# A change to a kernel

A Trainium2 kernel in Tile. Each change is traced through the code before it is run; then its result is given, and at the end why.

## The inputs

From the reference program:

~~~python
D_MODEL = 1024
BATCH = 1
SEQ = 2048
DEPTH = 1
HEAD_DIM = 64
RWKV_HEADS = 8
RWKV_WIDTH = RWKV_HEADS * HEAD_DIM
DECAY_LORA = 32
AAA_LORA = 32
ATTN_HEADS = 8
ATTN_WIDTH = ATTN_HEADS * HEAD_DIM
MIX_WIDTH = RWKV_WIDTH + ATTN_WIDTH
Q_RANK = 256
KV_RANK = 128
IDX_HEADS = 4
IDX_DIM = 64
TOPK_MAX = 256
Q_BLOCK = 128
NORM_EPS = 1e-6
LN_EPS = 1e-5
GN_EPS = 64e-5
SHIFT_SIZES = [RWKV_WIDTH, RWKV_WIDTH, RWKV_WIDTH, DECAY_LORA, AAA_LORA]
SHIFT_COLS = sum(SHIFT_SIZES)
IN_SIZES = [SHIFT_COLS, RWKV_WIDTH, Q_RANK, KV_RANK, IDX_DIM, IDX_HEADS, ATTN_WIDTH]
IN_COLS = sum(IN_SIZES)
SHIFT_SPLITS = np.cumsum(SHIFT_SIZES)[:-1].tolist()
IN_SPLITS = np.cumsum(IN_SIZES)[:-1].tolist()
kernel_name = "hymba_rwkv7_dsa_hybrid"
_drawn_inputs = setup_inputs
def setup_inputs(seed: int = 0) -> dict:
    key = jax.random.key(seed)
    ks = jax.random.split(key, 24)
    L = DEPTH
    f32 = jnp.float32
    nrm = lambda k, shape, scale: scale * jax.random.normal(k, shape, f32)
    gain = lambda k, shape: 1.0 + 0.05 * jax.random.normal(k, shape, f32)
    hd = (L, RWKV_HEADS, HEAD_DIM)
    return {
        "x": nrm(ks[0], (BATCH, SEQ, D_MODEL), 1.0),
        "norm_g": gain(ks[1], (L, D_MODEL)),
        "w_in": nrm(ks[2], (L, D_MODEL, IN_COLS), D_MODEL ** -0.5),
        "mu_shift": jax.random.uniform(ks[3], (L, SHIFT_COLS), f32),
        "w0": jax.random.uniform(ks[4], (L, RWKV_WIDTH), f32, -2.0, 2.0),
        "w_up": nrm(ks[5], (L, DECAY_LORA, RWKV_WIDTH), 0.5 * DECAY_LORA ** -0.5),
        "a0": nrm(ks[6], (L, RWKV_WIDTH), 0.5),
        "a_up": nrm(ks[7], (L, AAA_LORA, RWKV_WIDTH), 0.5 * AAA_LORA ** -0.5),
        "k_k": 0.85 + 0.05 * jax.random.normal(ks[8], hd, f32),
        "k_a": gain(ks[9], hd),
        "r_k": nrm(ks[10], hd, 0.1),
        "gn_g": gain(ks[11], hd),
        "gn_b": nrm(ks[12], hd, 0.02),
        "q_norm_g": gain(ks[13], (L, Q_RANK)),
        "kv_norm_g": gain(ks[14], (L, KV_RANK)),
        "w_uq": nrm(ks[15], (L, Q_RANK, ATTN_WIDTH), Q_RANK ** -0.5),
        "w_uk": nrm(ks[16], (L, ATTN_HEADS, KV_RANK, HEAD_DIM), KV_RANK ** -0.5),
        "w_uv": nrm(ks[17], (L, ATTN_HEADS, KV_RANK, HEAD_DIM), KV_RANK ** -0.5),
        "w_qidx": nrm(ks[18], (L, Q_RANK, IDX_HEADS * IDX_DIM), Q_RANK ** -0.5),
        "kidx_g": gain(ks[19], (L, IDX_DIM)),
        "kidx_b": nrm(ks[20], (L, IDX_DIM), 0.02),
        "w_out": nrm(ks[21], (L, MIX_WIDTH, D_MODEL), MIX_WIDTH ** -0.5),
        "final_g": gain(ks[22], (D_MODEL,)),
    }
def setup_inputs(seed=0):
    import zlib
    import numpy as np
    out = dict(_drawn_inputs(seed))
    spreads = {}
    factors = {'k_k': 200.0,
     'gn_g': 9.408,
     'gn_b': 24.479,
     'q_norm_g': 6.994,
     'kv_norm_g': 8.0,
     'kidx_g': 7.665,
     'kidx_b': 8.0,
     'w_up': 2.828,
     'k_a': 2.845,
     'r_k': 2.78}
    for name, (base, spread) in spreads.items():
        noise = np.random.default_rng([zlib.crc32(name.encode()), seed]).standard_normal(out[name].shape)
        drawn = base * np.exp(spread * noise) if base else spread * noise
        out[name] = __import__('jax').numpy.asarray(drawn.astype(out[name].dtype))
    for name, factor in factors.items():
        out[name] = (out[name] * factor).astype(out[name].dtype)
    return out
~~~

## The kernel

This version passes the check below. Parts that the changes do not touch are left out, as marked.

~~~python
from contextlib import ExitStack, contextmanager
import concourse.bass as bass
import concourse.tile as tile
from concourse import mybir
from concourse._compat import with_exitstack
F32 = mybir.dt.float32
F32R = mybir.dt.float32r
BF16 = mybir.dt.bfloat16
I32 = mybir.dt.int32
U16 = mybir.dt.uint16
F16 = mybir.dt.float16
AF = mybir.ActivationFunctionType
OP = mybir.AluOpType
AX = mybir.AxisListType
PSUM = bass.MemoryType.PSUM
T = 2048
D = 1024
NB = 16
NG = 4
KD = 8
HD = 64
NP = 4
TOPK = 256.0
BIG = 2.0 ** 100
STEPS = 12
LOW = -3.0e38
DEC = 0.6065306597126334
C_R, C_K, C_V, C_WD, C_GR, C_QD, C_KV, C_KI, C_WI, C_GA = (
    0, 512, 1024, 1536, 1600, 2112, 2368, 2496, 2560, 2564)
@with_exitstack
def kernel_body(ctx: ExitStack, tc: tile.TileContext, x, norm_g, w_in, mu_shift, w0, w_up, a0, a_up,
# ... lines 32 to 34 left out
    V, S, G, PE = nc.vector, nc.scalar, nc.gpsimd, nc.tensor
    dma = nc.sync.dma_start
    uid = [0]
    def nm(s):
        uid[0] += 1
        return f"{s}_{uid[0]}"
    consts = ctx.enter_context(tc.tile_pool(name="consts", bufs=1))
    def const(shape, dt, name):
        return consts.tile(shape, dt, name=name, tag=name)
    def dram(shape, dt, name):
        return tc.dram_tile(shape, dt, name=name)
# ... lines 46 to 59 left out
    def on_act(b):
        return b % 2 == 0
# ... lines 62 to 77 left out
    def colvec(ap, n, name):
        t = const([128, n], F32, name)
        dma(t, ap.rearrange("(n p) -> p n", p=128))
        return t
    def vectors():
        mu_r = colvec(mu_shift[0, 0:1536], 12, "mu_r")
        om_r = const([128, 12], F32, "om_r")
        V.tensor_scalar(om_r, mu_r, -1.0, 1.0, op0=OP.mult, op1=OP.add)
        mu_w = const([128, 1], F32, "mu_w")
        for s in range(2):
            dma(mu_w[s * 64:(s + 1) * 64], mu_shift[0, 1536:1600].rearrange("(p o) -> p o", o=1))
        om_w = const([128, 1], F32, "om_w")
        V.tensor_scalar(om_w, mu_w, -1.0, 1.0, op0=OP.mult, op1=OP.add)
        w0c = colvec(w0[0], 4, "w0c")
        a0c = colvec(a0[0], 4, "a0c")
        kkc = colvec(k_k[0].rearrange("h d -> (h d)"), 4, "kkc")
        kac = colvec(k_a[0].rearrange("h d -> (h d)"), 4, "kac")
        oka = const([128, 4], F32, "oka")
        V.tensor_scalar(oka, kac, -1.0, 1.0, op0=OP.mult, op1=OP.add)
        qgc = colvec(q_norm_g[0], 2, "qgc")
        kvgc = colvec(kv_norm_g[0], 1, "kvgc")
        kig = const([128, 1], F32, "kig")
        kib = const([128, 1], F32, "kib")
        for s in range(2):
            dma(kig[s * 64:(s + 1) * 64], kidx_g[0].rearrange("(p o) -> p o", o=1))
            dma(kib[s * 64:(s + 1) * 64], kidx_b[0].rearrange("(p o) -> p o", o=1))
        rkc = colvec(r_k[0].rearrange("h d -> (h d)"), 4, "rkc")
        gng = colvec(gn_g[0].rearrange("h d -> (h d)"), 4, "gng")
        gnb = colvec(gn_b[0].rearrange("h d -> (h d)"), 4, "gnb")
        return dict(mu_r=mu_r, om_r=om_r, mu_w=mu_w, om_w=om_w, w0c=w0c, a0c=a0c, kkc=kkc, kac=kac, oka=oka, qgc=qgc, kvgc=kvgc, kig=kig, kib=kib, rkc=rkc, gng=gng, gnb=gnb)
    def rpow(out_ap, in_ap):
        G.tensor_tensor(out_ap, in_ap, mhalf[:in_ap.shape[0], :in_ap.shape[-1]], op=OP.pow)
    def f32(ap):
        return ap.bitcast(F32)
    @contextmanager
    def later(n=1):
        old = tc.cur_priority
        tc.cur_priority = old + n * 1000000
        yield
        tc.cur_priority = old
    def pools(stack, name, side):
        return (stack.enter_context(tc.tile_pool(name=name, bufs=1, side=side, reuse_waits="tile")),
                stack.enter_context(tc.tile_pool(name=name + "p", bufs=1, side=side, space=PSUM, reuse_waits="tile")))
    with ExitStack() as left, ExitStack() as right:
        env = dict(locals())
        with ExitStack() as sl:
            env["ps_"], env["pss"] = pools(sl, "pS", "left")
            with ExitStack() as sr:
                env["pa"], env["ps"] = pools(sr, "pX", "right")
                phase_as(env)
            sr = ExitStack()
            env["pr"], env["psr"] = pools(sr, "pR", "right")
            phase_r(env)
            sr.close()
        env["pa"], env["ps"] = pools(left, "pT", "left")
        with later(2):
            behind = phase_t(env)
        env["pa"], env["ps"] = pools(right, "pW", "right")
        V.tensor_reduce(any_bad, bad, axis=AX.X, op=OP.max)
        rows = env["ps"].tile([128, 512], F32, name="rows", tag="po", bufs=3)
        PE.matmul(rows[0:1, 0:1], any_bad, ones1, start=True, stop=True)
        V.tensor_scalar(flag, rows[0:1, 0:1], 0.5, None, op0=OP.is_gt)
        with later(3):
            phase_w(env, behind)
    redo = nc.values_load(flag, min_val=0, max_val=1)
    with tc.If(redo > 0):
        again(env)
    if dbg:
        for n in dbg:
            v = locals().get(n)
            for i, t in enumerate(v if isinstance(v, list) else [v]):
                if t is None:
                    continue
                if t.dtype == F32R:
                    t = f32(t)
                o = nc.dram_tensor(f"dbg_{n}_{i}", list(t.shape), t.dtype, kind="ExternalOutput").ap()
                dma(o, t)
class NS:
    def __init__(self, d):
        self.__dict__.update(d)
def picker(e, tls, KI, wi_a, wi_s, fast, spare=None):
    tc, dma, V, S, G, PE, f32, nm = e.tc, e.dma, e.V, e.S, e.G, e.PE, e.f32, e.nm
# ... lines 160 to 179 left out
    def queries(j):
# ... lines 181 to 187 left out
        for hp in range(2):
            pq = e.pss.tile([128, 2, 256], F32, name=nm("lg"), tag="lg", bufs=2)
            for h in range(2):
                for k in range(2):
                    wh = wqh[:, k, 2 * hp + h].rearrange("p a b -> p (a b)")
                    wl = wql[:, k, 2 * hp + h].rearrange("p a b -> p (a b)")
                    PE.matmul(pq[:, h], wh, cq[0][:, k], start=k == 0, stop=False)
                    PE.matmul(pq[:, h], wh, cq[1][:, k], start=False, stop=False)
                    PE.matmul(pq[:, h], wl, cq[0][:, k], start=False, stop=k == 1)
            sl = slice(2 * hp, 2 * hp + 2)
            S.activation(qh[:, sl], pq, AF.Copy)
            V.tensor_tensor(ql[:, sl], pq, f32(qh)[:, sl], op=OP.subtract)
        return qh, ql
    def scores(b, qh, ql):
# ... lines 202 to 204 left out
        for c0 in range(0, n, 512):
            w = min(512, n - c0)
            wp = max(w, 256)
            for h in range(4):
                lg = e.pss.tile([128, 512], F32, name=nm("lg"), tag="lg", bufs=2)
                PE.matmul(lg[:, :wp], qh[:, h, q0:q0 + 128], KI[:, c0:c0 + wp], start=True, stop=False)
                PE.matmul(lg[:, :wp], ql[:, h, q0:q0 + 128], KI[:, c0:c0 + wp], start=False, stop=True)
                rl = tls([128, 512], F32, "rl", 2)
                S.activation(rl[:, :w], lg[:, :w], AF.Relu, scale=wi_a[:, b, h:h + 1])
# ... lines 214 to 224 left out
    def setup_fast():
        for i in range(STEPS + 1):
            V.memset(halves[:, i:i + 1], 0.5 ** (i + 1))
        V.memset(powers[:, 0:1], -1.0)
        V.memset(powers[:, 1:3], -2.0 / 3.0)
        for i in range(8):
            V.memset(iota8[:, i:i + 1], i + 1.0)
    def quick(b, xs, on_act):
        n = (b + 1) * 128
        TE = G if on_act else V
# ... lines 235 to 243 left out
        def col(i, w=1):
            return st[:, i:i + w]
# ... lines 246 to 301 left out
    def exact(b, xs, on_act):
# ... lines 303 to 316 left out
        def col(i):
            return st[:, i:i + 1]
# ... lines 319 to 335 left out
        def rejected(cnt0, thr, res):
            c = st[:, cnt0:cnt0 + 16]
            if on_act:
                V.tensor_scalar(c, c, float(n), 0.5, op0=OP.add, op1=OP.mult)
            V.scalar_tensor_tensor(c, c, thr, c, op0=OP.is_lt, op1=OP.mult)
            V.tensor_reduce(col(res), c, axis=AX.X, op=OP.max)
# ... lines 342 to 359 left out
        V.memset(col(42), 0.0)
        for i, c0 in enumerate(range(0, n, 512)):
            w = min(512, n - c0)
            xc = xs[:, c0:c0 + w]
# ... lines 364 to 374 left out
    def choose(js):
        for j in js:
            qh, ql = queries(j)
            for b in (2 * j, 2 * j + 1):
                xs = scores(b, qh, ql)
                with e.later():
                    (quick if fast else exact)(b, xs, e.on_act(b))
                yield
    def setup():
        setup_s()
        if fast:
            setup_fast()
    return setup, choose
def again(env):
    e = NS(env)
    with ExitStack() as st:
        e.ps_, e.pss = e.pools(st, "pS", "left")
        def tls(shape, dt, tag, bufs=1):
            return e.ps_.tile(shape, dt, name=e.nm(tag), tag=tag, bufs=bufs)
        KI = tls([128, T], F32R, "KI")
        e.G.dma_start(KI, e.d_ki)
        wi = tls([128, 2, NB, 4], F32, "wi")
        e.dma(wi, e.d_wi)
        setup, choose = picker(e, tls, KI, wi[:, 0], wi[:, 1], False)
        setup()
        for _ in choose(range(7, 0, -1)):
            pass
    with ExitStack() as st:
        env["pa"], env["ps"] = e.pools(st, "pT", "left")
        phase_t(env)
    with ExitStack() as st:
        env["pa"], env["ps"] = e.pools(st, "pW", "right")
        phase_w(env)
def phase_as(env):
    e = NS(env)
    nc, tc, pa, ps, dma, V, S, G, PE, f32, rpow, nm = (
        e.nc, e.tc, e.pa, e.ps, e.dma, e.V, e.S, e.G, e.PE, e.f32, e.rpow, e.nm)
    ident = e.ident
    def tl(shape, dt, tag, bufs=1):
        return pa.tile(shape, dt, name=nm(tag), tag=tag, bufs=bufs)
    def pst(shape, tag, bufs=1):
        return ps.tile(shape, F32, name=nm(tag), tag=tag, bufs=bufs)
    def t2(dt=F32):
        return tl([128, 512], dt, "t2", 6)
    def tls(shape, dt, tag, bufs=1):
        return e.ps_.tile(shape, dt, name=nm(tag), tag=tag, bufs=bufs)
    gb = tl([128, D], F32, "gb")
    dma(gb, bass.AP(tensor=e.norm_g.tensor, offset=e.norm_g.offset, ap=[[0, 128], [1, D]]))
    KI = tls([128, T], F32R, "KI")
# ... lines 424 to 426 left out
    def spare(b):
        if b not in spares:
            spares[b] = tl([128, D], F32, "xt", 2)
        return spares[b]
# ... lines 431 to 434 left out
    def lora_weights():
        raw = tl([128, KD, 128], F32, "wraw", 1).rearrange("p a b -> p (a b)").rearrange("p (a b) -> p a b", a=2)
        V.memset(raw, 0.0)
        for s in (0, 64):
            dma(raw[s:s + 32, 0, :], e.w_up[0])
            dma(raw[s + 32:s + 64, 1, :], e.a_up[0])
        S.activation(w2s, raw, AF.Copy)
        V.tensor_tensor(w2s[64:128], raw[64:128], f32(w2s)[64:128], op=OP.subtract)
    def load_w(cols, pad=False, raw=None):
        if raw is None:
            raw = tl([128, KD, 128], F32, "wraw", 1)
        src = e.w_in[0].rearrange("(k p) c -> p k c", p=128)
        if pad:
            G.memset(raw, 0.0)
        for t0, s0, w in cols:
            dma(raw[:, :, t0:t0 + w], src[:, :, s0:s0 + w])
        wh = tl([128, KD, 128], F32R, "wh", 3)
        wl = tl([128, KD, 128], F32R, "wl", 3)
        S.activation(wh, raw, AF.Copy)
        V.tensor_tensor(wl, raw, f32(wh), op=OP.subtract)
        return wh, wl
    XH, XL = {}, {}
    def x_group(g):
        xh = tl([128, KD, 512], F32R, "xh", 2)
        xl = tl([128, KD, 512], F32R, "xl", 2)
        XH[g], XL[g] = xh, xl
        for tb in range(4 * g, 4 * g + 4):
            xt = tls([128, T], F32, "xs", 2)[:, :D] if tb % 4 >= 2 else tl([128, D], F32, "xt", 2)
            dma(xt, e.x[0, tb * 128:(tb + 1) * 128, :])
            st = tl([128, 4], F32, "xst", 4)
            tcol = slice((tb % 4) * 128, (tb % 4) * 128 + 128)
            S.activation(xl[:, :, tcol], xt.rearrange("p (k c) -> p k c", k=KD), AF.Square, accum_out=st[:, 0:1])
            V.tensor_scalar(st[:, 1:2], st[:, 0:1], 1.0 / D, 1e-6, op0=OP.mult, op1=OP.add)
            rpow(st[:, 2:3], st[:, 1:2])
            V.scalar_tensor_tensor(xt, xt, st[:, 2:3], gb, op0=OP.mult, op1=OP.mult)
            for hf in range(2):
                pt = pst([128, 4, 128], "tr", 2)
                for k in range(4):
                    kk = hf * 4 + k
                    PE.transpose(pt[:, k], xt[:, kk * 128:(kk + 1) * 128], ident)
                sl = (slice(None), slice(hf * 4, hf * 4 + 4), slice((tb % 4) * 128, (tb % 4) * 128 + 128))
                S.activation(xh[sl], pt, AF.Copy)
                V.tensor_tensor(xl[sl], pt, f32(xh)[sl], op=OP.subtract)
        if g >= 2:
            dma(e.d_x[g - 2][0], f32(xh))
            dma(e.d_x[g - 2][1], f32(xl))
    def x_again(g):
        XH[g] = tl([128, KD, 512], F32R, "xh", 2)
        XL[g] = tl([128, KD, 512], F32R, "xl", 2)
        G.dma_start(XH[g], e.d_x[g - 2][0])
        G.dma_start(XL[g], e.d_x[g - 2][1])
    def proj(w, g):
        wh, wl = w
        pm = pst([128, 512], "pm", 3)
        for k in range(KD):
            PE.matmul(pm, wh[:, k], XH[g][:, k], start=k == 0, stop=False)
            PE.matmul(pm, wh[:, k], XL[g][:, k], start=False, stop=False)
            PE.matmul(pm, wl[:, k], XH[g][:, k], start=False, stop=k == KD - 1)
        return pm
    def shift(pm, blk, mu, om):
        m1 = tl([128, 513], F32, "m1", 1)
        G.tensor_copy(m1[:, 0:1], carry[:, blk:blk + 1])
        S.activation(m1[:, 1:513], pm, AF.Copy, scale=mu)
        xs = t2()
        V.scalar_tensor_tensor(xs, pm, om, m1[:, 0:512], op0=OP.mult, op1=OP.add)
        G.tensor_copy(carry[:, blk:blk + 1], m1[:, 512:513])
        return xs
    def row_rsqrt(sqs, ncol, scale, eps, floor=None):
        sm = pst([128, 512], "sm", 1)
        rhs = e.ones1 if ncol == 1 else e.ones2
        for tb in range(4):
            for i, sq in enumerate(sqs):
                PE.matmul(sm[:, tb * ncol:(tb + 1) * ncol], sq[:, tb * 128:(tb + 1) * 128], rhs,
                          start=i == 0, stop=i == len(sqs) - 1)
        ss = tl([128, 16], F32, "ss", 2)
        n = 4 * ncol
        if floor is None:
            V.tensor_scalar(ss[:, :n], sm[:, :n], scale, eps, op0=OP.mult, op1=OP.add)
        else:
            V.tensor_scalar(ss[:, :n], sm[:, :n], floor, None, op0=OP.max)
        rs = tl([128, 16], F32, "rs", 2)
        rpow(rs[:, :n], ss[:, :n])
        return rs
    def row_spread(rs, ncol):
        pb = pst([128, 512], "tr", 2)
        w = 128 // ncol
        if ncol == 2:
            rx = t2()
            V.tensor_copy(rx.rearrange("p (a b) -> p a b", b=w), rs[:, :8, None].to_broadcast([128, 8, w]))
        for tb in range(4):
            src = rs[:, tb:tb + 1].to_broadcast([128, 128]) if ncol == 1 else rx[:, tb * 128:tb * 128 + 128]
            PE.transpose(pb[:, tb * 128:(tb + 1) * 128], src, ident)
        return pb
    def split(t, h, l):
        S.activation(h, t, AF.Copy)
        V.tensor_tensor(l, t, f32(h), op=OP.subtract)
    def split_store(t, dst, sl):
        h = t2(F32R)
        l = t2(F32R)
        split(t, h, l)
        dma(dst[0][sl], f32(h))
        dma(dst[1][sl], f32(l))
    uq = {}
    def query_weights():
        raw = tls([128, 2, 512], F32, "eq", 1)
        dma(raw, e.w_uq[0].rearrange("(k p) c -> p k c", p=128))
        for i in range(2):
            uq[i] = tls([128, 2, 512], F32R, "x16", 2)
        S.activation(uq[0], raw, AF.Copy, scale=0.125)
        V.scalar_tensor_tensor(uq[1], raw, 0.125, f32(uq[0]), op0=OP.mult, op1=OP.subtract)
    def index_proj(g, ws):
        t = t2()
        S.activation(t[0:68], proj(ws[0], g)[0:68], AF.Copy)
        qr, sqs = [], []
        for j in range(2):
            pm = proj(ws[1 + j], g)
            qr.append(t2())
            S.activation(qr[j], pm, AF.Copy)
        return t, qr
    def index_group(g, t, qr):
        sqs = []
        for j in range(2):
            sqs.append(t2())
            S.activation(sqs[j], qr[j], AF.Square)
        rsq = row_rsqrt(sqs, 1, 1.0 / 256, 1e-6)
        pt = pst([128, 4, 64], "tr", 2)
        for k in range(4):
            PE.transpose(pt[:, k], t[0:64, k * 128:(k + 1) * 128], ident[0:64, 0:64])
        kn = t2().rearrange("p (a b c) -> p a b c", a=4, b=2)
        st = tl([128, 4, 6], F32, "bst", 2)
        mv = tl([128, 4, 2], F32, "bmv", 2)
        rs = tl([128, 4], F32, "brs", 2)
        for k in range(4):
            V.bn_stats(st[:, k], pt[:, k])
            V.bn_aggr(mv[:, k], st[:, k])
        ve = tl([128, 4], F32, "bve", 2)
        V.tensor_scalar(ve, mv[:, :, 1], 1e-5, None, op0=OP.add)
        rpow(rs, ve)
        for k in range(4):
            V.tensor_scalar(kn[:, k], pt[:, k][:, None, :].to_broadcast([128, 2, 64]),
                            mv[:, k, 0:1], rs[:, k:k + 1], op0=OP.subtract, op1=OP.mult)
        pk = pst([128, 512], "tr", 2)
        for k in range(4):
            PE.transpose(pk[:, k * 128:(k + 1) * 128], kn[:, k].rearrange("p a b -> p (a b)"), ident)
        kf = t2()
        V.tensor_scalar(kf, pk, e.kig, e.kib, op0=OP.mult, op1=OP.add)
        sl = slice(g * 512, g * 512 + 512)
        S.activation(KI[:, sl], kf, AF.Copy)
        V.tensor_tensor(KI[64:128, sl], kf[64:128], f32(KI)[64:128, sl], op=OP.subtract)
        pt = pst([128, 4, 4], "sm", 1)
        for k in range(4):
            PE.transpose(pt[:, k], t[64:68, k * 128:(k + 1) * 128], ident[64:68, 64:68])
        S.activation(wi_a[:, 4 * g:4 * g + 4], pt, AF.Abs, scale=0.5)
        S.activation(wi_s[:, 4 * g:4 * g + 4], pt, AF.Sign)
        pb = row_spread(rsq, 1)
        ch = tls([128, 2, 512], F32R, "qh")
        cl = tls([128, 2, 512], F32R, "ql")
        for j in range(2):
            V.scalar_tensor_tensor(qr[j], qr[j], e.qgc[:, j:j + 1], pb, op0=OP.mult, op1=OP.mult)
            split(qr[j], ch[:, j], cl[:, j])
        dma(e.d_cq[0][:, :, sl], f32(ch))
        dma(e.d_cq[1][:, :, sl], f32(cl))
        for p in range(NP):
            pq = pst([128, 512], "pm", 3)
            cs = slice(p * 128, p * 128 + 128)
            for j in range(2):
                PE.matmul(pq, uq[0][:, j, cs], ch[:, j], start=j == 0, stop=False)
                PE.matmul(pq, uq[0][:, j, cs], cl[:, j], start=False, stop=False)
                PE.matmul(pq, uq[1][:, j, cs], ch[:, j], start=False, stop=j == 1)
            split_store(pq, e.d_q, (slice(None), p, sl))
    def lora(pm, g):
        xs = shift(pm, 12, e.mu_w, e.om_w)
        for r0 in (0, 64):
            S.activation(xs[r0:r0 + 32], xs[r0:r0 + 32], AF.Tanh)
        wh = tl([128, 512], F32R, "lh", 1)
        wl = tl([128, 512], F32R, "ll", 1)
        S.activation(wh, xs, AF.Copy)
        V.tensor_tensor(wl, xs, f32(wh), op=OP.subtract)
        def part(p, which, bias, dst):
            def finish():
                pl = pst([128, 512], "tr", 2)
                sl = slice(p * 128, p * 128 + 128)
                PE.matmul(pl, w2s[:, which, sl], wh, start=True, stop=False)
                PE.matmul(pl, w2s[:, which, sl], wl, start=False, stop=True)
                at = t2()
                S.activation(at, pl, AF.Sigmoid, bias=bias[:, p:p + 1])
                dma(dst[p][:, g * 512:g * 512 + 512], at)
            return finish
        return [part(p, *x) for p in range(NP) for x in ((1, e.a0c, e.d_a), (0, e.w0c, e.d_sw))]
    ukv = {}
    def latent_weights():
        raw = tl([128, KD, 128], F32, "wraw", 1).rearrange("p a b -> p (a b)").rearrange("p (a b) -> p a b", a=2)
        dma(raw[:, 0].rearrange("p (h d) -> p h d", h=8), e.w_uk[0].rearrange("h r d -> r h d"))
        dma(raw[:, 1].rearrange("p (h d) -> p h d", h=8), e.w_uv[0].rearrange("h r d -> r h d"))
        for i, n in enumerate(("wh", "wl")):
            ukv[i] = tl([128, KD, 128], F32R, n, 3).rearrange("p a b -> p (a b)").rearrange("p (a b) -> p a b", a=2)
        split(raw, ukv[0], ukv[1])
    def latent(pm, g):
        t = t2()
        S.activation(t, pm, AF.Copy)
        sq = t2()
        S.activation(sq, t, AF.Square)
        rs = row_rsqrt([sq], 1, 1.0 / 128, 1e-6)
        parts = []
        wh, wl = ukv[0], ukv[1]
        def norm():
            pb = row_spread(rs, 1)
            V.scalar_tensor_tensor(t, t, e.kvgc, pb, op0=OP.mult, op1=OP.mult)
            parts.extend((t2(F32R), t2(F32R)))
            split(t, *parts)
        def keys_of(p):
            def job():
                h, l = parts
                pk = pst([128, 512], "tr", 2)
                ws = slice(p * 128, p * 128 + 128)
                PE.matmul(pk, wh[:, 0, ws], h, start=True, stop=False)
                PE.matmul(pk, wh[:, 0, ws], l, start=False, stop=False)
                PE.matmul(pk, wl[:, 0, ws], h, start=False, stop=True)
                split_store(pk, e.d_kt, (slice(None), p, slice(g * 512, g * 512 + 512)))
            return job
        def values_of(k):
            def job():
                h, l = parts
                pv = pst([128, 512], "tr", 2)
                ts = slice(k * 128, k * 128 + 128)
                PE.matmul(pv, h[:, ts], wh[:, 1], start=True, stop=False)
                PE.matmul(pv, l[:, ts], wh[:, 1], start=False, stop=False)
                PE.matmul(pv, h[:, ts], wl[:, 1], start=False, stop=True)
                v = t2()
                V.tensor_copy(v, pv)
                dma(e.d_vt[:, 4 * g + k], v.rearrange("p (a b) -> p a b", a=NP))
            return job
        return [norm] + [f(i) for i in range(4) for f in (keys_of, values_of)]
    def keys(p):
        def job(pm, g):
            gsl = slice(g * 512, g * 512 + 512)
            ks = shift(pm, 4 + p, e.mu_r[:, 4 + p:5 + p], e.om_r[:, 4 + p:5 + p])
            dma(e.d_k[p][:, gsl], ks)
            sq = t2()
            S.activation(sq, ks, AF.Square, scale=e.kkc[:, p:p + 1])
            rs = row_rsqrt([sq], 2, None, None, floor=1e-24)
            def finish():
                pb = row_spread(rs, 2)
                kk = t2()
                V.scalar_tensor_tensor(kk, ks, e.kkc[:, p:p + 1], pb, op0=OP.mult, op1=OP.mult)
                dma(e.d_kk[p][:, gsl], kk)
            return finish
        return job
    def shifted(p, blk, dst):
        def job(pm, g):
            xs = shift(pm, blk + p, e.mu_r[:, blk + p:blk + p + 1], e.om_r[:, blk + p:blk + p + 1])
            dma(dst[p][:, g * 512:g * 512 + 512], xs)
        return job
    def gate(p, dst):
        def job(pm, g):
            sg = t2()
            S.activation(sg, pm, AF.Silu)
            dma(dst[p][:, g * 512:g * 512 + 512], sg)
        return job
    jobs = dict(kv=([(0, C_KV, 128)], latent), lora=([(0, C_WD, 64), (64, C_WD, 64)], lora))
    for p in range(NP):
        c = p * 128
        jobs.update({f"r{p}": ([(0, C_R + c, 128)], shifted(p, 0, e.d_r)), f"gr{p}": ([(0, C_GR + c, 128)], gate(p, e.d_gr)),
                     f"k{p}": ([(0, C_K + c, 128)], keys(p)), f"v{p}": ([(0, C_V + c, 128)], shifted(p, 8, e.d_v)),
                     f"ga{p}": ([(0, C_GA + c, 128)], gate(p, e.d_ga))})
    def visit(gs, rounds, nxt=()):
        late = []
        for i, names in enumerate(rounds):
            some = [(load_w(jobs[n][0]), jobs[n][1]) for n in names.split()]
            if "kv" in names.split():
                latent_weights()
            for gi, g in enumerate(gs):
                for w, job in some:
                    pm = proj(w, g)
                    for _ in range(2):
                        if late:
                            late.pop(0)()
                    f = job(pm, g)
                    if f:
                        late += f if isinstance(f, list) else [f]
                if i == len(rounds) - 1:
                    while late:
                        late.pop(0)()
                    if nxt:
                        x_again(nxt[gi])
            yield
    def index_weights():
        raws = tls([128, 2, KD, 128], F32, "xm", 1)
        ws = [load_w([(0, C_KI, 64), (64, C_WI, 4)], pad=True)]
        if not hasattr(e, "kig"):
            e.__dict__.update(e.vectors())
            env.update(e.__dict__)
        return ws + [load_w([(0, C_QD + j * 128, 128)], raw=raws[:, j]) for j in range(2)]
    def mix(*gens):
        while next(gens[0], gens) is not gens:
            for x in gens[1:]:
                next(x, None)
    order = (2, 3, 0, 1)
    x_group(2)
    ws = index_weights()
    query_weights()
    x_group(3)
    for i, g in enumerate(order):
        t, qr = index_proj(g, ws)
        index_group(g, t, qr)
        if i < 2:
            x_group(order[i + 2])
    lora_weights()
    stored = dma(e.d_ki, f32(KI))
    with tc.issue_after(stored.ins):
        dma(e.d_wo, e.w_out[0].rearrange("(m p) d -> p m d", p=128))
    dma(e.d_wi, wi)
    setup_s()
    shares = choose((7, 6, 5, 4, 3, 1, 2))
    for _ in range(2):
        next(shares)
    mix(visit((0, 1), ["r0 gr0 k0", "lora v0 ga0", "kv r1", "gr1 k1", "v1 ga1", "r2 gr2", "k2 v2", "ga2 r3", "gr3 k3",
                       "v3 ga3"], (2, 3)), shares)
    mix(visit((2, 3), ["r0 gr0 k0", "lora v0 ga0", "kv r1", "gr1 k1", "v1 ga1", "r2 gr2", "k2 v2", "ga2 r3 gr3",
                       "k3 v3 ga3"]), shares)
    for _ in shares:
        pass
def phase_r(env):
    e = NS(env)
    nc, tc, pa, ps, dma, V, S, G, PE, f32, rpow, nm, ident = (
        e.nc, e.tc, e.pr, e.psr, e.dma, e.V, e.S, e.G, e.PE, e.f32, e.rpow, e.nm, e.ident)
    C = 64
    NC = 4
    W = 2 * C
    NU = 2 * NC
    HALF = (slice(0, 64), slice(64, 128))
    Q = [slice(32 * q, 32 * q + 32) for q in range(4)]
    ORDER = mybir.DependencyInfo(mybir.DependencyClass.NoSync, mybir.DependencyReason.DATA)
    def tl(shape, dt, tag, bufs=1):
        return pa.tile(shape, dt, name=nm(tag), tag=tag, bufs=bufs)
    def pst(shape, tag, bufs=1):
        return ps.tile(shape, F32, name=nm(tag), tag=tag, bufs=bufs)
    restart = tl([128, NC, C], F32, "restart")
    V.memset(restart, 1.0)
    V.memset(restart[:, :, 0:1], 0.0)
    mask = tl([128, 2, 2, C], F32, "mask")
    V.memset(mask, 1.0)
    for i in range(2):
        V.memset(mask[HALF[i], i, 0], -1.0)
        V.memset(mask[64 * i:64 * i + 32, i, 0, 32:64], 1.0)
        for hs in HALF:
            for m, op in ((0, OP.is_gt), (1, OP.is_ge)):
                G.affine_select(mask[hs, i, m], mask[hs, i, m], pattern=[[1, C]], base=0, channel_multiplier=-1,
                                compare_op=op, fill=0.0)
    hsum = tl([128, 2, 64], F32, "hsum")
    V.memset(hsum, 0.0)
    for h in range(2):
        V.memset(hsum[HALF[h], h], 1.0)
    SB = []
    for j in range(2):
        SB.append(tl([128, 2, 2, 2, 64], F32, f"S{j}"))
        G.memset(SB[j], 0.0)
    fl = lambda t: t.rearrange("p a b -> p (a b)")
    def prep(tq, i, eC, scaled_after):
        sl = slice(tq * W, tq * W + W)
        u = NS(dict(ps=(i, 2 + i), sl=sl, i=i))
        ld = tl([128, 5, NC, C], F32, "ld", 2)
        u.vt = tl([128, 2, C + W], F32, "vt", 4)
        dma(ld.rearrange("p q (g o) c -> p q g (o c)", g=2),
            e.d_rw.rearrange("p q (g i) t -> p q g i t", i=2)[:, :, :, i, sl])
        v = e.d_v4.rearrange("p (g i) t -> p g i t", i=2)[:, :, i]
        if tq:
            dma(u.vt, v[:, :, tq * W - C:tq * W + W])
        else:
            dma(u.vt[:, :, C:], v[:, :, sl])
        if not tq:
            G.memset(u.vt[:, :, 0:C], 0.0)
        sw, kk, a, r, k = (ld[:, n] for n in range(5))
        u.r = r
        half = [slice(2 * g, 2 * g + 2) for g in range(2)]
        L = tl([128, NC, C], F32, "L")
        V.tensor_tensor_scan(fl(L), fl(restart), fl(sw), 0.0, OP.mult, OP.add)
        eL = eLs[i]
        S.activation(eL[:, :, 1:], L, AF.Exp, scale=-DEC)
        S.activation(L, L, AF.Exp, scale=DEC)
        u.eC = eC[:, i]
        S.activation(u.eC, eL[:, :, C], AF.Copy)
        u.X = tl([128, NC, 2, C], F32, "X", 6)
        u.BK = tl([128, NC, 2, C], F32, "BK", 4)
        bp, kp = u.BK[:, :, i], u.BK[:, :, 1 - i]
        V.tensor_tensor(bp, kk, a, op=OP.mult)
        ka = tl([128, NC, C], F32, "ka")
        for p, hf in zip(u.ps, half):
            V.tensor_scalar(ka[:, hf], a[:, hf], e.kac[:, p:p + 1], e.oka[:, p:p + 1], op0=OP.mult, op1=OP.add)
        V.tensor_tensor(k, k, ka, op=OP.mult)
        V.tensor_tensor(kp, k, L, op=OP.mult)
        V.tensor_tensor(bp, bp, L, op=OP.mult)
        V.tensor_tensor(u.X[:, :, 0], kk, eL[:, :, 0:C], op=OP.mult)
        V.tensor_tensor(u.X[:, :, 1], r, eL[:, :, 1:], op=OP.mult)
        u.E = tl([128, 2, NC, 2 * C], F32, "E", 6)
        mk = mask[:, i].rearrange("p a b -> p (a b)")[:, None, :].to_broadcast([128, NC, 2 * C])
        pe = [pst([128, NC, 2 * C], "rp", 2) for h in range(2)]
        for c in range(NC):
            for h in range(2):
                PE.matmul(pe[h][:, c], u.BK[HALF[h], c].rearrange("p a b -> p (a b)"),
                          u.X[HALF[h], c].rearrange("p a b -> p (a b)"), start=True, stop=True)
        for h in range(2):
            V.tensor_tensor(u.E[:, h], pe[h], mk, op=OP.mult)
        for p, hf in zip(u.ps, half):
            V.scalar_tensor_tensor(r[:, hf], r[:, hf], e.rkc[:, p:p + 1], k[:, hf], op0=OP.mult, op1=OP.mult)
        pb = pst([128, 2, W], "rp", 2)
        PE.matmul(fl(pb), fl(hsum), fl(u.r), start=True, stop=True)
        u.bv = tl([128, 2, W], F32, "bv", 8)
        V.tensor_tensor(u.bv, pb, u.vt[:, :, C:], op=OP.mult)
        bk = u.BK.rearrange("p c a b -> p c (a b)")
        with tc.issue_after(scaled_after):
            G.tensor_tensor(bk, bk, u.eC[:, :, None].to_broadcast([128, NC, 2 * C]), op=OP.mult)
        return u
    def prep2(u):
        u.BT = tl([128, NC, 128], F32, "BT", 4)
        u.SV = tl([128, NC, 128], F32, "SV", 4)
        pt = pst([128, NC, 128], "rp", 2)
        for c in range(NC):
            PE.transpose(pt[:, c], u.BK[:, c].rearrange("p a b -> p (a b)"), ident)
        S.activation(u.BT, pt, AF.Copy)
        pt = pst([128, NC, 128], "rp", 2)
        for c in range(NC):
            g, o = divmod(c, 2)
            if u.i:
                PE.transpose(pt[0:64, c], u.vt[:, g, (o + 1) * C:(o + 2) * C], ident)
            else:
                PE.transpose(pt[:, c], u.vt[:, g, o * C:o * C + 128], ident)
        hs = HALF[1 - u.i]
        S.activation(u.SV[hs], pt[hs], AF.Copy)
    def systems(us):
        du = e.dram([2, 2, NU, 32, 32], F32, nm("du"))
        A = tl([128, 32, 32], F32, "A")
        for i, u in enumerate(us):
            for k in range(2):
                ps_ = slice(64 * i + k * 32, 64 * i + k * 32 + 32)
                dma(du[i, k].rearrange("u s t -> s u t"),
                    u.E[ps_, :, :, k * 32:k * 32 + 32].rearrange("s h c t -> s (h c) t"))
        dma(A.rearrange("l s t -> l (s t)"),
            du.rearrange("i k u s t -> (i k u) (s t)")[None].to_broadcast([4, 32, 1024]))
        return A
    def inverse(A):
        dx = e.dram([2, 2, NU, 32, 32], F32, nm("dx"))
        Xr = tl([128, 8, 32], F32, "Xr")
        G.memset(Xr, 0.0)
        for j in range(4):
            G.memset(Xr.rearrange("p i t -> p (i t)")[32 * j:32 * j + 32, j:256:36], 1.0)
        tmp = tl([128, 8, 32], F32, "Xtmp")
        for s in range(31):
            m, w = s // 4 + 1, 31 - s
            G.tensor_tensor(tmp[:, :m, :w], Xr[:, :m, s:s + 1].to_broadcast([128, m, w]),
                            A[:, s:s + 1, s + 1:].to_broadcast([128, m, w]), op=OP.mult)
            m_ = G.tensor_tensor(Xr[:, :m, s + 1:], Xr[:, :m, s + 1:], tmp[:, :m, :w], op=OP.add)
        dma(dx.rearrange("i k u (r j) t -> j (i k u) r t", j=4), Xr)
        TT = tl([128, NU, 32], F32, "TT", 2)
        for i in range(2):
            for k in range(2):
                dma(TT[Q[2 * i + k]], dx[i, k].rearrange("u s t -> s u t"))
        return TT, m_.ins
    def chain(us, TT, eC, y, n, o):
        j = (2 * n + o) % 2
        S0, S1 = SB[j], SB[1 - j]
        slots = [(i, g, h) for g in range(2) for h in range(2) for i in range(2)]
        def read(plane, pr):
            first = {}
            for g, i in ((0, 0), (0, 1), (1, 0), (1, 1)):
                m = PE.matmul(pr[HALF[i], g], us[i].X[:, 2 * g + o, plane], fl(S0[:, i, g]),
                              start=i not in first, stop=False, skip_group_check=True)
                if i in first:
                    tc.add_manual_dep(m.ins, first[i].ins.name, ORDER, reason="first of its half")
                else:
                    first[i] = m
            for i, g, h in slots:
                rows = slice(0, 128) if plane else HALF[1 - i]
                m = PE.matmul(pr[HALF[i], g, HALF[h]], us[i].E[rows, h, 2 * g + o, plane * C:plane * C + C],
                              us[i].SV[rows, 2 * g + o, HALF[h]], start=False, stop=True, skip_group_check=True)
                tc.add_manual_dep(m.ins, first[i].ins.name, ORDER, reason="first of its half")
            return pr
        def solve(k):
            for i, g, h in slots:
                r = Q[2 * i + k]
                PE.matmul(pz[r, g, HALF[h]], TT[r, h * NC + 2 * g + o], R[r, g, HALF[h]], start=True, stop=True,
                          skip_group_check=True)
            for i, u in enumerate(us):
                r = Q[2 * i + k]
                S.activation(u.SV[r, o::2], pz[r], AF.Copy, scale=-1.0)
        R = tl([128, 2, 128], F32, "R")
        both = pst([128, 2, 2, 128], "ch", 1)
        pr, pz = read(0, both[:, 0]), both[:, 1]
        S.activation(R, pr, AF.Copy)
        SP = tl([128, 2, 2, 64], F32, "SP")
# ... lines 925 to 929 left out
        for i, g, h in slots:
            c = 2 * g + o
            PE.matmul(pr[Q[2 * i + 1], g, HALF[h]], us[i].E[Q[2 * i], h, c, 32:64], us[i].SV[Q[2 * i], c, HALF[h]],
                      start=False, stop=True, skip_group_check=True)
        for i in range(2):
            S.activation(R[Q[2 * i + 1]], pr[Q[2 * i + 1]], AF.Copy)
        solve(1)
        pS = pst([128, 2, 2, 64], "ch", 1)
        for i, g, h in slots:
            PE.matmul(pS[HALF[h], i, g], us[i].BT[:, 2 * g + o, HALF[h]], us[i].SV[:, 2 * g + o, HALF[h]],
# ... lines 940 to 942 left out
        S.activation(y[:, o::2], read(1, pst([128, 2, 128], "rp", 2)), AF.Copy)
        return m.ins
    def tail_norm(y):
        yv = y.rearrange("t c (h i) -> t (c h) i", h=2)
# ... lines 947 to 956 left out
        V.tensor_tensor(yv, yv, bc(st[:, 2]), op=OP.mult)
        return m.ins
    def tail_out(us, y):
        pt = pst([128, NC, 2, C], "ch", 1)
        for c in range(NC):
            PE.transpose(pt[:, c].rearrange("p a b -> p (a b)"), y[:, c], ident)
        for i, u in enumerate(us):
            yo = tl([128, 2, W], F32, "yo", 2)
            gr = tl([128, 2, W], F32, "gr", 2)
            dma(gr, e.d_gr4.rearrange("p (g i) t -> p g i t", i=2)[:, :, u.i, u.sl])
            for g, p in enumerate(u.ps):
                S.activation(yo[:, g].rearrange("p (a b) -> p a b", a=2), pt[:, 2 * g:2 * g + 2, i], AF.Identity,
                             scale=e.gng[:, p:p + 1], bias=e.gnb[:, p:p + 1])
# ... lines 970 to 976 left out
    N = T // W
    def behind(ins):
        return tc.issue_after(ins) if ins else ExitStack()
    def begin(n):
        return NS(dict(n=n, eC=tl([128, 2, NC], F32, "eC", 4), us=[]))
    batch = {}
    first = G.memset(eLs[0][:, :, 0:1], 1.0).ins
    with e.later():
        for n in range(2):
            batch[n] = b = begin(n)
# ... lines 987 to 994 left out
    for n in range(N):
        b = batch.pop(n)
        new = batch[n + 2] = begin(n + 2) if n + 2 < N else None
        nx = batch.get(n + 1)
        with e.later():
            if nx:
                nx.TT, first = inverse(nx.A)
            if b0:
                with behind(first):
                    tail_norm(y0)
            if new:
                with behind(state):
                    new.us.append(prep(n + 2, 0, new.eC, first))
        y = tl([128, NC, 128], F32, "y", 2)
        state = chain(b.us, b.TT, b.eC, y, n, 0)
        with e.later():
            if nx:
                for u in nx.us:
                    prep2(u)
            if new:
                with behind(state):
                    new.us.append(prep(n + 2, 1, new.eC, first))
                new.A = systems(new.us)
        state = chain(b.us, b.TT, b.eC, y, n, 1)
        with e.later():
            if b0:
                tail_out(b0.us, y0)
        y0, b0 = y, b
    with e.later():
        tail_norm(y0)
        tail_out(b0.us, y0)
def phase_t(env):
    e = NS(env)
    nc, tc, pa, ps, dma, V, S, G, PE, f32, rpow, nm, ident = (
        e.nc, e.tc, e.pa, e.ps, e.dma, e.V, e.S, e.G, e.PE, e.f32, e.rpow, e.nm, e.ident)
    C = 512
    HALF = (slice(0, 64), slice(64, 128))
    def tl(shape, dt, tag, bufs=1):
        return pa.tile(shape, dt, name=nm(tag), tag=tag, bufs=bufs)
    def pst(shape, tag, bufs=1):
        return ps.tile(shape, F32, name=nm(tag), tag=tag, bufs=bufs)
# ... lines 1036 to 1041 left out
    KT, VT, Q, MK, GA = {}, {}, {}, {}, {}
    def chunk_in(p, c):
        cs = slice(c * C, c * C + C)
        k = tl([128, 2, C], F32R, "kt", 4)
        for i in range(2):
            dma(f32(k)[HALF[i]], e.d_kt[i][:, p, cs].rearrange("(h d) t -> d h t", h=2))
        v = tl([128, 4, 128], F32, "vt", 5)
        dma(v, e.d_vt[:, 4 * c:4 * c + 4, p])
        KT[p, c], VT[p, c] = k, v
    def queries_in(p, c):
        Q[p, c] = []
        for i in range(2):
            q = tl([128, 2, 256], F32R, f"q{i}", 2)
            for s in range(2):
                dma(f32(q)[HALF[s]], e.d_q[i][:, p, c * 256:c * 256 + 256].rearrange("(h d) t -> d h t", h=2))
            Q[p, c].append(q)
    def load(p, b):
        if b % 4 == 0:
            chunk_in(p, b // 4)
        if b % 2 == 0:
            queries_in(p, b // 2)
        mk = MK[p, b] = tl([128, T], BF16, "mk", 3)
        dma(mk[:, :(b + 1) * 128], e.d_mask[b])
        ga = GA[p, b] = tl([128, 128], F32, "ga", 5)
        return dma(ga, e.d_ga[p][:, b * 128:b * 128 + 128]).ins
    def scores(p, b, out):
        n = (b + 1) * 128
# ... lines 1069 to 1073 left out
        sums = tl([128, 2], F32, "sums", 3)
        for nt, c0 in enumerate(range(0, n, C)):
            w = min(C, n - c0)
            wp = max(w, 256)
            k = KT[p, nt]
            for h in range(2):
                pS = pst([128, C], "s", 2)
                PE.matmul(pS[:, :wp], qh[:, h, qs], k[:, h, :wp], start=True, stop=False)
                PE.matmul(pS[:, :wp], ql[:, h, qs], k[:, h, :wp], start=False, stop=True)
                V.tensor_tensor_reduce(out=rows[h][:, c0:c0 + w], in0=pS[:, :w], in1=mk[:, c0:c0 + w],
                                       scale=1.0, scalar=LOW, op0=OP.add, op1=OP.max,
# ... lines 1085 to 1087 left out
        for h in range(2):
            V.tensor_reduce(mx[:, h, 4:5], mx[:, h, :nt], axis=AX.X, op=OP.max, negate=True)
            marks[p, b] = S.activation(rows[h][:, :n], rows[h][:, :n], AF.Exp, bias=mx[:, h, 4:5],
                                       accum_out=sums[:, h:h + 1]).ins
        out.extend((rows, sums))
    def attend(p, b, rows, sums):
        ts = slice(b * 128, b * 128 + 128)
        rs = tl([128, 2, 2], F32R, "rs", 2)
# ... lines 1096 to 1107 left out
        def weights(kb, m):
            pt = pst([128, 2, 2, 128], "tr", 2)
            for i in range(m):
                for h in range(2):
                    PE.transpose(pt[:, i, h], rows[h][:, (kb + i) * 128:(kb + i) * 128 + 128], ident)
            w = tl([128, 2, 2, 128], F32, "pt", 4)
            S.activation(w[:, :m], pt[:, :m], AF.Copy)
            return w
        def values(kb, m, w):
            for i in range(m):
                v = VT[p, (kb + i) // 4]
                for h in range(2):
                    PE.matmul(po[HALF[h]], v[:, (kb + i) % 4, HALF[h]], w[:, i, h],
                              start=kb + i == 0, stop=kb + i == b)
# ... lines 1122 to 1135 left out
    load(*units[0])
    for i, u in enumerate(units + [None]):
        out = []
        ready, stores = stores, []
        if i + 1 < len(units):
            with tc.issue_after(load(*units[i + 1])):
                for x in ready:
                    dma(*x)
# ... lines 1144 to 1147 left out
        if last:
            parts.append(attend(*last))
        while parts:
            parts = [g for g in parts if next(g, parts) is not parts]
        last = (*u, *out) if u else None
    for x in stores:
        dma(*x)
    at = {b: i for i, (p, b) in enumerate(units) if p == NP - 1}
    return {b: marks[units[at[b] + 4]] for b in at if at[b] + 4 < len(units)}
def phase_w(env, behind={}):
    e = NS(env)
    nc, tc, pa, ps, dma, V, S, G, PE, f32, rpow, nm, ident = (
        e.nc, e.tc, e.pa, e.ps, e.dma, e.V, e.S, e.G, e.PE, e.f32, e.rpow, e.nm, e.ident)
    def tl(shape, dt, tag, bufs=1):
        return pa.tile(shape, dt, name=nm(tag), tag=tag, bufs=bufs)
    def pst(shape, tag, bufs=1):
        return ps.tile(shape, F32, name=nm(tag), tag=tag, bufs=bufs)
    fg = tl([128, D], F32, "fg")
    dma(fg, bass.AP(tensor=e.final_g.tensor, offset=e.final_g.offset, ap=[[0, 128], [1, D]]))
    wh = tl([128, 8, D], F32R, "wh")
# ... lines 1168 to 1172 left out
    for tb in range(NB):
# ... lines 1174 to 1177 left out
        dma(yr, e.d_y[:, :, ts])
        with tc.issue_after(behind[tb]) if tb in behind else ExitStack():
            S.activation(yh, yr, AF.Copy)
        V.tensor_tensor(yl, yr, f32(yh), op=OP.subtract)
# ... lines 1182 to 1184 left out
        for hf in range(2):
            ds = slice(hf * 512, hf * 512 + 512)
            po = pst([128, 512], "po", 3)
            for m in range(8):
                PE.matmul(po, yh[:, m], wh[:, m, ds], start=m == 0, stop=False)
                PE.matmul(po, yh[:, m], wl[:, m, ds], start=False, stop=False)
            for m in range(8):
                PE.matmul(po, yl[:, m], wh[:, m, ds], start=False, stop=m == 7)
            V.tensor_tensor(xr[:, ds], po, xr[:, ds], op=OP.add)
            S.activation(po, xr[:, ds], AF.Square, accum_out=st[:, hf:hf + 1])
# ... lines 1195 to 1199 left out
_INS = ['x', 'norm_g', 'w_in', 'mu_shift', 'w0', 'w_up', 'a0', 'a_up', 'k_k', 'k_a', 'r_k', 'gn_g', 'gn_b',
        'q_norm_g', 'kv_norm_g', 'w_uq', 'w_uk', 'w_uv', 'w_qidx', 'kidx_g', 'kidx_b', 'w_out', 'final_g']
_OUTS = [((1, 2048, 1024), 'float32')]
def kernel(**inputs):
# ... lines 1204 to 1207 left out
    from concourse.bass_utils import run_bass_kernel_spmd as _run
    nc = _bacc.Bacc("TRN2", target_bir_lowering=False, num_devices=1)
    arrays, args = {}, []
    for name in _INS:
        a = _np.ascontiguousarray(inputs[name])
        arrays[f"in_{name}_dram"] = a
        args.append(nc.dram_tensor(f"in_{name}_dram", a.shape, _mybir.dt.from_np(a.dtype), kind="ExternalInput").ap())
    for i, (shape, dtype) in enumerate(_OUTS):
        dt = _mybir.dt.from_np(_np.dtype(dtype))
        args.append(nc.dram_tensor(f"out_{i}_dram", shape, dt, kind="ExternalOutput").ap())
    with _tile.TileContext(nc, schedule_with_timeline_sim=True) as tc:
        kernel_body(tc, *args)
    r = _run(nc, [arrays], core_ids=[0])
    return r.results[0]["out_0_dram"]
~~~

## The check

Each version is built for the chip and then run in the instruction-level simulator with its race detector on. The run must end, and the outputs must be finite and agree with the reference within bounds. A version can fail by a data race, a semaphore race, a deadlock, NaN or inf, wrong values, a read of memory that it has not written, or a refusal by the build. The simulator fills memory that was never written with NaN and refuses most reads of bytes that still belong to an earlier tile. Tile gives a tile its slot at its first write; tiles of one tag take their slots in the order in which the code first writes them, while other ready work may be reordered; a deadlock over slots is found when the kernel is built.

## Change 1, to the kernel above

~~~diff
--- before.py
+++ after.py
@@ -600,8 +600,9 @@
             for j in range(2):
                 PE.matmul(pq, uq[0][:, j, cs], ch[:, j], start=j == 0, stop=False)
                 PE.matmul(pq, uq[0][:, j, cs], cl[:, j], start=False, stop=False)
-                PE.matmul(pq, uq[1][:, j, cs], ch[:, j], start=False, stop=j == 1)
+                m = PE.matmul(pq, uq[1][:, j, cs], ch[:, j], start=False, stop=j == 1)
             split_store(pq, e.d_q, (slice(None), p, sl))
+        return m.ins
     def lora(pm, g):
         xs = shift(pm, 12, e.mu_w, e.om_w)
         for r0 in (0, 64):
@@ -725,20 +726,33 @@
             e.__dict__.update(e.vectors())
             env.update(e.__dict__)
         return ws + [load_w([(0, C_QD + j * 128, 128)], raw=raws[:, j]) for j in range(2)]
-    def mix(*gens):
-        while next(gens[0], gens) is not gens:
-            for x in gens[1:]:
-                next(x, None)
+    def mix(main, other, skip):
+        for i, _ in enumerate(main):
+            if i not in skip:
+                next(other, None)
+    def gates(gs, rounds):
+        for names in rounds:
+            some = [(load_w(jobs[n][0]), jobs[n][1]) for n in names.split()]
+            for g in gs:
+                for w, job in some:
+                    job(proj(w, g), g)
     order = (2, 3, 0, 1)
     x_group(2)
     ws = index_weights()
     query_weights()
     x_group(3)
-    for i, g in enumerate(order):
+    m = None
+    for g in order[:2]:
+        with tc.issue_after(m) if m else ExitStack():
+            t, qr = index_proj(g, ws)
+        m = index_group(g, t, qr)
+    gates(order[:2], ["gr0 ga0 gr1", "ga1 gr2", "ga2 gr3 ga3"])
+    ws = index_weights()
+    for g in order[2:]:
+        x_group(g)
+    for g in order[2:]:
         t, qr = index_proj(g, ws)
         index_group(g, t, qr)
-        if i < 2:
-            x_group(order[i + 2])
     lora_weights()
     stored = dma(e.d_ki, f32(KI))
     with tc.issue_after(stored.ins):
@@ -749,9 +763,8 @@
     for _ in range(2):
         next(shares)
     mix(visit((0, 1), ["r0 gr0 k0", "lora v0 ga0", "kv r1", "gr1 k1", "v1 ga1", "r2 gr2", "k2 v2", "ga2 r3", "gr3 k3",
-                       "v3 ga3"], (2, 3)), shares)
-    mix(visit((2, 3), ["r0 gr0 k0", "lora v0 ga0", "kv r1", "gr1 k1", "v1 ga1", "r2 gr2", "k2 v2", "ga2 r3 gr3",
-                       "k3 v3 ga3"]), shares)
+                       "v3 ga3"], (2, 3)), shares, (3, 6))
+    mix(visit((2, 3), ["r0 k0", "lora v0", "kv r1", "k1 v1", "r2 k2", "v2 r3", "k3 v3"]), shares, (2, 4, 6))
     for _ in shares:
         pass
 def phase_r(env):
~~~

### Trace

**Step 1. Hunks in order.**
- `index_group`: the last matmul is bound to `m`, and `m.ins` is returned.
- `mix` becomes `mix(main, other, skip)`. New `gates(gs, rounds)` uses tags `wh`/`wl` (3), `wraw` (1), PSUM `pm` (3), `t2` (6), and stores into `d_gr`/`d_ga`.
- Main sequence: groups 2 and 3 get index work with `tc.issue_after(m)`. Then come `gates`, a second `index_weights()` (tag `xm`, 1), `x_group(0)`, `x_group(1)`, and index work for 0 and 1.
- Rounds of `visit((2, 3), ...)`: all gates are removed, leaving seven rounds of two, one of them `"k1 v1"` straight after `"kv r1"`. The skip sets (3, 6) and (2, 4, 6) are new.

**Step 2. The returned handle.** Is `m` bound at `return m.ins`? The loops over `p` and `j` always run, so yes. The edge puts the projections of group 3 behind the last query matmul of group 2, which is earlier in code and needs nothing from group 3. No cycle arises. In the first trip `m` is None and `ExitStack()` stands in, an imported name.

**Step 3. `gates` coverage.** The three rounds name gr0 ga0 gr1, ga1 gr2, ga2 gr3 ga3: all eight, for groups 2 and 3. A round loads at most three weights into three `wh` and three `wl` slots. The old `ws` is last read by `index_proj(3, ws)`, earlier in code. `gate` returns None, so nothing is lost by ignoring the result. Each `sg` is one transient `t2` tile. Groups 0 and 1 keep their gates in the first visit, so every column of `d_gr` and `d_ga` is written.

**Step 4. Second `index_weights()`.** Would `vectors()` allocate its constants twice? `if not hasattr(e, "kig")` is false the second time. The `xm` tile reuses one slot whose readers are the two earlier splits. The three weights take the three slots freed after `gates`. `uq` (tag `x16`) stays live across the gates, and no printed line of the new stretch writes that tag.

**Step 5. `xh`/`xl`, 2 slots.** Groups 2 and 3 are last read by `gates`, then `x_group(0)` and `x_group(1)` take the slots. `index_proj` of 0 and 1 follows, and the first visit reads `XH[0]` and `XH[1]`. Each is written before it is read, and groups 2 and 3 come back by `x_again` from `d_x`.

**Step 6. Shares.** `choose` yields 7 × 2 = 14 times. Two are taken first, the first mix takes 10 − 2 = 8, the second 7 − 3 = 4: 14. The order of `shares` is untouched.

**Step 7. Late jobs of the second visit.** `late` is popped two per projection, so fewer projections mean a slower drain. By hand:
- `"r0 k0"`: k0 of group 2 adds a finish, popped at r0 of group 3; k0 of group 3 adds one.
- `"lora v0"`: lora of g2 pops it and adds 8; v0 pops 2, leaving 6. lora of g3 pops 2, leaving 4, and adds 8: 12. v0 pops 2: 10.

Does the second `lh` (1 slot) get stuck, with four readers of the first still to come? Those parts are popped first in, first out, ahead of any reader of the new `lh`. They need only `tr` and `t2` tiles whose predecessors do not depend on the new `lh`. They may be scheduled ahead, so this does not close a cycle.

**Step 8. Round `"kv r1"`.** kv of g2: pop 2 (8 left), `latent` adds 9: 17. r1: 15. kv of g3: 13, adds 9: 22. r1: 20, namely 2 lora parts, 9 jobs of latent 2, 9 jobs of latent 3. Neither `norm` has run. Live in `t2`: `t` of group 2 and `t` of group 3. Both latent `rs` tiles are live as well, in 2 slots.

**Step 9. Round `"k1 v1"`.** Call latent 2's jobs n, K0, V0, K1, V1, K2, V2, K3, V3.
- k1 of g2: pops the 2 lora parts. The job writes `ks` and `sq`; `finish` keeps `ks`. Its `rs` is a third one and waits for n of group 2, which follows shortly and does not need it. Live: t(2), t(3), ks.
- v1 of g2: pops n and K0. n writes h2 and l2 (5 live), then t(2) is freed. K0's `split_store` takes two more: h2, l2, t(3), ks plus 2 = 6. This just fits. `xs` of v1 is transient.
- k1 of g3: pops V0 (one transient) and K1 (two transient, 6). The job writes a second ks and `sq`: 6, and `sq` goes once its row sums are taken. Live: h2, l2, t(3), ks(2), ks(3) = 5.
- v1 of g3: pops V1 (one transient, 6), then K2. K2 runs `split_store(pk, ...)` with `h = t2(F32R)` and `l = t2(F32R)`, both alive at `V.tensor_tensor(l, t, f32(h), ...)`. That makes 5 + 2 = 7 tiles in 6 slots.

**Step 10. Can anything free a slot before `l` of K2?**
- h2 and l2: read later by V2, K3 and V3. V2 needs a `t2` tile for `v` only after its matmuls, but K3 must write its own `h` and `l`, and V3 comes after K3. These matmuls themselves read h2/l2 into `tr` (2 slots). V2 can fill one, but its copy needs a `t2` tile behind `l`, so V3 can never obtain its place and h2 stays held.
- t(3): held until `norm` of group 3 splits it, which writes two later `t2` tiles.
- ks(2), ks(3): held until their `finish` writes `kk`, a later `t2` tile.
- `h` of K2: read by the very subtraction that writes `l`.

Tiles of tag `t2` are first written in code order, so every release needs a tile behind `l`, and `l` needs a release. Reordering other ready work gives no way out. The cycle is closed.

**Step 11. Does the count agree with the passing order?** There `ga0` adds two projections, so r1 of g3 leaves 16 jobs with n and K0 done and h2, l2, t(3) live. `gr1` of g2 pops V0 and K1. k1 of g2 pops V1 and K2, then adds ks: 4 live. `gr1` of g3 pops V2 and K3, peak 6. k1 of g3 pops V3 and n of group 3, freeing h2, l2 and t(3) before the second ks. The next round peaks at ks, ks, h3, l3 plus 2 = 6. The count never exceeds six, and the removed gate projections were what kept it there. The first visit keeps its rounds.

**Step 12. Weighing.** The gate moves, the second weight load, the group slots and the shares close. The `t2` shortage in `"k1 v1"` follows from static counts and holds on every schedule, and it is met while slots are allocated in the build, before any simulated value. The left-out parts of `picker`, such as `quick`, cannot add slots to `t2`, whose `bufs` is the printed 6. The forecast is a deadlock over slots found when the kernel is built.

Verdict before the run: it deadlocks (chance of passing: 4 in 100).

### Result

The version deadlocked.

~~~text
DeadlockException: Deadlock detected!
Tile m1_1220_7047 (needed by I-7048, InstTensorCopy from kernel.py::496) is waiting for a slot of tag 'm1' of pool 'pX' (bufs=1); all of that tag's slots are held by m1_1177_6808.
Tile wraw_1257_7229 (needed by I-7230, InstDMACopy from kernel.py::450) is waiting for a slot of tag 'wraw' of pool 'pX' (bufs=1); all of that tag's slots are held by wraw_1254_7223.
Tile rs_1170_6764 (needed by I-6765, InstTensorTensor from kernel.py::109) is waiting for a slot of tag 'rs' of pool 'pX' (bufs=2); all of that tag's slots are held by rs_1125_6541, rs_1149_6652.
Tile wh_1255_7225 (needed by I-7227, InstActivation from kernel.py::453) is waiting for a slot of tag 'wh' of pool 'pX' (bufs=3); all of that tag's slots are held by wh_1097_6395, wh_1209_6995, wh_1212_7001.
Tile t2_1176_6803 (needed by I-6805, InstTensorTensor from kernel.py::530) is waiting for a slot of tag 't2' of pool 'pX' (bufs=6); all of that tag's slots are held by t2_1121_6530, t2_1145_6639, t2_1152_6685, t2_1153_6686, t2_1166_6751, t2_1175_6802.
Tile tr_1217_7037 (needed by I-7038, InstMatmult from kernel.py::651) is waiting for a slot of tag 'tr' of pool 'pXp' (bufs=2); all of that tag's slots are held by tr_1174_6798, tr_1215_7030.
Tile pm_1234_7114 (needed by I-7115, InstMatmult from kernel.py::490) is waiting for a slot of tag 'pm' of pool 'pXp' (bufs=3); all of that tag's slots are held by pm_1171_6766, pm_1214_7005, pm_1222_7054.
If the tiles on a line above must be live at the same time, raise bufs= for their tag or give some of them another tag.
  line 1231, in kernel: with _tile.TileContext(nc, schedule_with_timeline_sim=True) as tc:
~~~

## Trying a fix

Step 9 found it: `t2_1176_6803` is `l` of K2; its six holders are t(3) 1121, ks(2) 1145, h2/l2 1152/1153, ks(3) 1166 and K2's `h` 1175. Repair: drain the latent jobs before more `ks` accumulate; reordering the second visit's rounds needs no extra slot.

~~~diff
--- before.py
+++ after.py
@@ -765,5 +765,5 @@
     mix(visit((0, 1), ["r0 gr0 k0", "lora v0 ga0", "kv r1", "gr1 k1", "v1 ga1", "r2 gr2", "k2 v2", "ga2 r3", "gr3 k3",
                        "v3 ga3"], (2, 3)), shares, (3, 6))
-    mix(visit((2, 3), ["r0 k0", "lora v0", "kv r1", "k1 v1", "r2 k2", "v2 r3", "k3 v3"]), shares, (2, 4, 6))
+    mix(visit((2, 3), ["r0 k0", "lora v0", "kv r1", "v1 r2", "v2 r3", "k1 v3", "k2 k3"]), shares, (2, 4, 6))
     for _ in shares:
         pass
~~~

After `"kv r1"`, two rounds keep only transient `xs` tiles, so `t2` peaks at five: h2, l2, t(3) and one split pair. At k1 only K2, V2, K3 and V3 of group 3 remain, and later finishes are popped before `ks` accumulates. `rs` needs two slots. Every round still loads two weights beside the latent pair, and the share count stays 14. A later fault hidden by the build's refusal is the remaining risk; passing is likely. Chance of passing: 80 in 100.

The patched version passed the check.

The run confirms that the new round order lets `t2` fit in its six slots and that outputs agree. The patched version was not run on a chip. The patch cures the fault: it adds no wait and takes back none of the moved gates; it gives up only the old pairing of jobs in rounds. The moved gates, second weight load and skip sets passed together with it, so none is proven alone. The code shows no second place to mend.

## Why change 1 failed

The deciding rule is that tiles of one tag are first written in code order, which the check states: a `t2` tile cannot pass one written earlier in the code, so a slot whose release needs a later `t2` tile is lost to it. Before the change, the projections of `ga0` and `gr1` protected these lines: each popped two more `late` jobs, which ended group 2's latent work before the second `ks`.

On a chip. The build stops while the instructions are being ordered, so no program exists and nothing reaches a chip.

The trace in hindsight. The forecast was right. Step 9 decided it, with step 10 closing the cycle and step 11 giving the contrast. The job counts hold on recounting: 10 before `"kv r1"`, 20 after it and 14 after `"k1 v1"`, against 16 after `"kv r1"` in the passing order; the shares are 2 + 8 + 4 = 14.

Step 9 followed only the third `rs`. The fourth, rs_1170, waits as well, with the `rs` of latent group 3 and of group 2's keys in the 2 slots; their release hangs on the same `t2` tiles. The patched version clears that wait too, with `bufs` unchanged for both tags. Its pass also supports the steps on the second `index_weights()` and the moved gates, though not each alone. The finding did not rest on left-out lines.

To carry over. When rounds that drain a deferred job list are shortened or reordered, recount the list at each projection and add up the live tiles of the shared tag at each job, including tiles that jobs queued later still hold.
